# A change to a kernel

A Trainium2 kernel in raw Bass. Each change is traced through the code before it is run; then its result is given, and at the end why.

## The inputs

From the reference program:

~~~python
D_MODEL = 1024
BATCH = 1
SEQ = 512
DEPTH = 2
HEAD_DIM = 64
ROPE_DIMS = HEAD_DIM // 4
ROPE_THETA = 500000.0
Q_BLOCK = 128
CONV_W = 3
CONV_WIDTH = 512
DIFF_HEADS = 4
DIFF_V_DIM = 2 * HEAD_DIM
NSA_HEADS = 8
NSA_GROUPS = 2
NSA_HPG = NSA_HEADS // NSA_GROUPS
CMP_BLOCK = 32
CMP_STRIDE = 16
SEL_BLOCK = 64
SEL_TOPK = 16
N_LOCAL_SEL = 2
WINDOW = 512
PHI_HIDDEN = 128
BRANCH_WIDTH = 512
N_BRANCHES = 3
D_FF = 2816
ALPHA = (2 * DEPTH) ** 0.25
BETA = (8 * DEPTH) ** -0.25
LN_EPS = 1e-5
NEG = -1e30
BIG = 1e30
COL_SIZES = (CONV_WIDTH, CONV_WIDTH, CONV_WIDTH,
             DIFF_HEADS * 2 * HEAD_DIM, DIFF_HEADS * 2 * HEAD_DIM, DIFF_HEADS * DIFF_V_DIM,
             NSA_HEADS * HEAD_DIM, 6 * NSA_GROUPS * HEAD_DIM, N_BRANCHES * NSA_HEADS,
             N_BRANCHES * D_MODEL)
D_IN = sum(COL_SIZES)
SPLIT_POINTS = tuple(int(c) for c in np.cumsum(COL_SIZES)[:-1])
N_MIXERS = 2
N_A_LAYERS = (DEPTH + 1) // 2
N_B_LAYERS = DEPTH // 2
RMS_EPS = 1e-6
def setup_inputs(seed=0):
    out = dict(first_inputs(seed))
    for name, value in second_inputs(seed + 1).items():
        if name != "x":
            out[name + "_2"] = value
    return out
def setup_inputs(seed=0):
    import zlib
    import numpy as np
    out = dict(_drawn_inputs(seed))
    spreads = {}
    factors = {'diff_lambda': 2.957,
     'diff_subln': 6.569,
     'ffn_conv_b': 3.234,
     'a_gate_b_2': 8.0,
     'b_w1_2': 8.0,
     'b_w2_2': 8.0,
     'b_a0_2': 3.055,
     'b_a1_2': 3.023,
     'b_a2_2': 3.154,
     'b_gn_b_2': 8.0,
     'nsa_cmp_pos': 4.416,
     'a_conv_b_2': 3.256,
     'a_b_out_2': 3.48}
    for name, (base, spread) in spreads.items():
        noise = np.random.default_rng([zlib.crc32(name.encode()), seed]).standard_normal(out[name].shape)
        drawn = base * np.exp(spread * noise) if base else spread * noise
        out[name] = __import__('jax').numpy.asarray(drawn.astype(out[name].dtype))
    for name, factor in factors.items():
        out[name] = (out[name] * factor).astype(out[name].dtype)
    return out
~~~

## The kernel

This version passes the check below. Parts that the changes do not touch are left out, as marked.

~~~python
import concourse.bass as bass
from concourse import mybir
from concourse.alu_op_type import AluOpType as ALU
from contextlib import ExitStack
import math
import numpy as np
F32 = mybir.dt.float32
F32R = mybir.dt.float32r
ACT = mybir.ActivationFunctionType
AXX = mybir.AxisListType.X
P = 128
S = 512
D = 1024
KT = D // P
ST = S // P
DEPTH = 2
HD = 64
# ... lines 18 to 22 left out
NCMP = (S - CMP_BLOCK) // CMP_STRIDE + 1
DFF = 2816
FT = DFF // P
# ... lines 26 to 28 left out
SCALE = HD ** -0.5
RING = 4
CHUNK = 8 * P
# ... lines 32 to 42 left out
Z_AB, Z_AC, Z_AV, Z_DQ, Z_DK, Z_NQ, Z_KC, Z_VC, Z_KS, Z_KW = 0, 4, 8, 12, 16, 20, 24, 25, 26, 27
# ... lines 44 to 48 left out
ROPE_HALF = 8
VSG_N = 2 * P + 3 * NH
PCOL = {}
# ... lines 52 to 66 left out
MH, MT = 4, 2
# ... lines 68 to 72 left out
K0 = math.exp(-0.5)
RC = S // P
QU = 4
CH = 64
NC = S // CH
RU = NC * KT // QU
U_WO = 3
SUB = 32
C_LRU_IN, C_LRU_GATE, C_LRU_OUT = 16, 4, 8
C_RKV, C_LORA, C_RWO = 24, 4, 8
# ... lines 83 to 95 left out
B_LORA = B_RWKV + KT
B_V = B_LORA + C_LORA
B_R = B_V + KT
B_RWO = B_R + KT
# ... lines 100 to 108 left out
SRC = {n: KT * i for i, n in enumerate(("lru_in", "lru_out", "q0", "o0", "up0", "rwo", "q1", "o1", "up1"))}
# ... lines 110 to 152 left out
def build(nc, a, out, stop=None):
    ctx = ExitStack()
    with ctx:
# ... lines 156 to 159 left out
        ps = ctx.enter_context(nc.psum_tensor("ps", [P, 8, 512], F32))
        def both(name, shape):
# ... lines 162 to 172 left out
        AH = over("source_hi", 8, KT, F32R)
        XH, XHF = AH, AH.bitcast(F32)
        Z = over("Z", 16, 28)
        PROB, PT = Z[:, 0:8, :], Z[:, 8:12, :]
        Y, YL = over("Y", 44, 12), over("Y_lo", 44, 12, F32R)
        SCR = Y[:, 4:12, :]
        PAIR = [over(f"PAIR{b}", 56 + 4 * b, RING) for b in range(2)]
# ... lines 180 to 184 left out
        SWAP = over("SWAP", 68, 2)
# ... lines 186 to 190 left out
        RS = sb("RS", [P, S])
# ... lines 192 to 199 left out
        N, NL = over("N", 56, KT), over("N_lo", 56, KT, F32R)
# ... lines 201 to 210 left out
        SOLVE_TMP = nc.alloc_sbuf_tensor_at("SOLVE_TMP", [P, 2 * P], F32, offset=const_base)
        GSIG = sb("GSIG", [P, ST, 3, NH])
        CST = sb("CST", [P, NCST])
        PAR = sb("PAR", [P, NPAR])
# ... lines 215 to 219 left out
        AM = sb("AM", [P, 2, 4, 4])
# ... lines 221 to 223 left out
        def cst(name):
            c, n = CCOL[name]
            return CST[:, c:c + n]
# ... lines 227 to 237 left out
        zc = sem("zc")
# ... lines 239 to 291 left out
        SPARE = RHF[:].rearrange("p j (e s) -> p (j e) s", e=2)
        VSGF = VSG[:].rearrange("p t n -> p (t n)")
        CSF = CS[:].rearrange("p t h n -> p (t h n)")
        cos0 = CCOL["cos"][0]
# ... lines 296 to 302 stand in the diff
        SOLVE = Z[:, 24:28, :].rearrange("p k s -> p (k s)").rearrange("p (i s t) -> p i s t", i=2, s=SUB)
        DIAG = [t.rearrange("p (e n t) -> p e n t", e=2, n=KT)[:, e]
                for t in (VSGF[:, 0:S], VSGF[:, S:2 * S], LEF[:, 0:S], LEF[:, S:2 * S]) for e in range(2)]
        BLOCKS = [Y[:, 8, i * QU * SUB:(i + 1) * QU * SUB].rearrange("p (q t) -> p q t", q=QU) for i in range(4)]
        ZI = CSF[:, 2 * QU * HD:2 * QU * HD + QU * SUB].rearrange("p (q t) -> p q t", q=QU)
        XT0 = CSF[:, 2 * QU * HD + QU * SUB:3 * QU * HD + QU * SUB]
        PU = RS[:].rearrange("p (a q i) -> p a q i", a=2, q=QU)
        YTOK = [SPARE[:, 6, i * QU * HD:(i + 1) * QU * HD].rearrange("p (q i) -> p q i", q=QU) for i in range(2)]
        YSQ = SPARE[:, 7, 0:QU * HD].rearrange("p (q i) -> p q i", q=QU)
        GN1, GN2, GN3 = [SPARE[:, 7, QU * HD + i * QU:QU * HD + i * QU + QU] for i in range(3)]
        TMP = [RS[:], over("TMP", 72, 1)[:, 0, :]]
        LANES = []
        for L in range(2):
            if L == 0:
                g1, g2, bktok, vtok, xt = Y[:, 11, :], TMP[1], Y[:, 9, :], SOLVE_TMP[:, 0:QU * HD], XT0
            else:
# ... lines 319 to 337 stand in the diff
        def cst2(name, i=0, n=None):
            c, m = C2COL[name]
            return CST2[:, c + i:c + (m if n is None else i + n)]
# ... lines 341 to 344 left out
        t_ready = sem("t_ready")
# ... lines 346 to 353 left out
        GB = sb("GB", [P, KT])
# ... lines 355 to 358 left out
        MEM_FACTOR, MEM_FACTOR_T = SOLVE_TMP[:, 0:S2], MS[:, 0, 0:2]
# ... lines 360 to 371 left out
        m_sc, m_max, m_exp, m_p, m_tr, m_pt, m_o = [sem(f"m_{k}") for k in ("sc", "max", "exp", "p", "tr", "pt", "o")]
# ... lines 373 to 377 left out
        rkv = sem("rkv")
        lora = sem("lora")
        lw = sem("lw")
        la = sem("la")
        kk = {k: sem(f"kk_{k}") for k in ("sum", "root", "cast", "done")}
        cum = sem("cum")
        rw = {k: sem(f"rw_{k}") for k in (
            "lora_a", "g2", "exp", "hat", "gram", "ext", "cut", "out0", "out1", "in", "solved", "back", "diag", "r", "prod", "bonus", "bv", "bias",
# ... lines 386 to 392 stand in the diff
        @block.sync
        def _(sp):
# ... lines 395 to 400 left out
            sp.dma_start(CST[:], a["cst"]).then_inc(cst_in, 16)
            sp.dma_start(PAR2[:], a["par2"]).then_inc(par2_in, 16)
# ... lines 403 to 413 left out
        def _(pe):
# ... lines 415 to 600 left out
                    ins = nc.tensor.transpose(ps[:, 6, kv * NB:kv * NB + NB], HB[:, kv, :], cst("ident")[0:NB, 0:NB])
# ... lines 602 to 625 left out
                        ins = nc.tensor.transpose(ps[0:NCMP, 4 + h // 4, (h % 4) * P:(h % 4) * P + P], CS[:, qi, h, :], cst("ident"))
# ... lines 627 to 656 left out
                            ins = nc.tensor.transpose(ps[:, 4 + c, t * P:t * P + P], YB[:, t, c, :], cst("ident"))
# ... lines 658 to 734 left out
            def gemm(first, tiles, hi, lo, free, base, src, bank=0, event=None, before=None, skewed=False, second=None, third=None, lanes=RING - 1, late=None):
                done = 0
                if src is not None:
                    first_quad(n_split(first), bank, hi, lo, src_lo, src, 1, (free, base), lanes, before, skewed, late)
                    done = 1
                if second is not None:
                    second()
                if event is not None:
                    other = (bank + RING) % 8
                    for j in range(RING):
                        if j == 1:
                            pe.wait_ge(in_add, IN_AT[event] + 1)
                            mm(ps[:, other + 3, :], cst("mean"), SQX[:, 0, :], start=True, stop=True).then_inc(rms_var, 1)
                        if j == 3:
                            pe.wait_ge(rms_std, event + 1)
                        product(n_split(first) + RING + j, j, other + j, hi, lo)
                    done = 2
                    if tiles > 2 * RING:
                        for j in range(RING):
                            pe.wait_ge(free, base + RING + j + 1)
                            product(n_split(first) + 2 * RING + j, j, bank + j, hi, lo)
                        done = 3
                if third is not None:
                    third()
                if tiles > done * RING:
                    with pe.Fori(done, tiles // RING) as i:
                        for j in range(RING):
                            pe.wait_ge(free, i * RING + (base + j + 1))
                            product(i * RING + (n_split(first) + j), j, bank + j, hi, lo)
# ... lines 764 to 885 left out
            def rkv_tile(first, n, turn, src):
                c = first + n
                pe.wait_ge(rkv, turn + 1)
                arrived(c // RING, c % RING)
                for k in range(KT):
                    ins = mm(ps[:, c % 4, :], w(c % RING, k), src[k], start=(k == 0), stop=(k == KT - 1))
                ins.then_inc(used, 1)
# ... lines 893 to 899 stand in the diff
                    for e in range(2):
                        own = b * 32 + 2 * n + e
                        ins = mm(ps[e * HD:e * HD + HD, bank, b * P:b * P + P], cst("ident")[:, own:own + 1].to_broadcast([P, HD]), ROWS,
                                 start=True, stop=True)
                return ins
            for k in range(KT):
                pe.wait_ge(mix, k + 1)
                for n in range(RING):
                    if k == 0:
                        pe.wait_ge(rkv, n + 1)
# ... lines 910 to 928 left out
                ins = mm(ps[:, 6, :], w(1, k), MIX[1][k], start=(k == 0), stop=(k == KT - 1))
            ins.then_inc(used, 1)
# ... lines 931 to 937 stand in the diff
            def lora_tiles(first, end):
                for n in range(first, end):
                    if n >= 3:
                        pe.wait_ge(lw, n - 2)
                        pe.wait_ge(la, 3 + n - 2)
# ... lines 943 to 945 left out
            def value_tile(n, first=0, end=KT):
                c = B_V + n
                if first == 0:
                    pe.wait_ge(rkv, KT + n + 1)
# ... lines 950 to 961 left out
            pe.wait_ge(rw["g2"], 1)
# ... lines 963 to 965 left out
            pe.wait_ge(la, 3 + KT)
            pe.wait_ge(kk["root"], 2)
            def kk_cast(n):
# ... lines 969 to 984 stand in the diff
            value_tile(1)
            kk_cast(2)
# ... lines 987 to 1015 left out
            for n in range(KT):
                c = B_R + n
                if n < RING:
                    pe.wait_ge(rkv, 2 * KT + n + 1)
# ... lines 1020 to 1029 left out
            pe.wait_ge(rw["bv"], KT)
            pe.wait_ge(rw["ext"], KT)
            def unit(u):
                c, L = u // 2, u % 2
# ... lines 1034 to 1057 stand in the diff
                    pe.wait_ge(rw["out"], u - 2)
                grams(BH, u, DECAY).then_inc(rw["g1"], 1)
            def key_grams(u):
                pe.wait_ge(rw["tok"], u + 1)
                grams(KH, u, KEY).then_inc(rw["g2g"], 1)
            def blocks_below(u):
                B, n0, t, c = unit(u)
                pe.wait_ge(rw["g1m"], u + 1)
# ... lines 1066 to 1072 stand in the diff
                B, n0, t, c = unit(u)
                pe.wait_ge(rw["xd"], u + 1)
                pe.wait_ge(rw["zc"], u + 1)
                for q in range(QU):
                    for b in (0, HD):
                        ins = mm(OFF[b:b + SUB, q * SUB:q * SUB + SUB], ZI[b + SUB:b + HD, q, :],
                                 B["xd"][b + SUB:b + HD, q, :], start=True, stop=True)
                ins.then_inc(rw["xt1"], 1)
            def key_parts(u):
                B, n0, t, c = unit(u)
# ... lines 1083 to 1090 stand in the diff
                B, n0, t, c = unit(u)
# ... lines 1092 to 1136 stand in the diff
            warm(7, 2, CST2)
            blocks_below(0)
            key_grams(0)
            inverse(0)
            key_parts(0)
# ... lines 1142 to 1149 stand in the diff
                if after:
                    decay_grams(u + 1)
                outputs(u)
                if after:
# ... lines 1154 to 1164 stand in the diff
                 late=lambda: pe.wait_ge(rw["out"], RU - 1))
            rms_out(8)
            tail(1)
        @block.scalar
        def _(act):
# ... lines 1170 to 1178 left out
            def round_run(quad, before):
                act.wait_ge(used, before)
# ... lines 1181 to 1230 left out
            for l in range(DEPTH):
# ... lines 1232 to 1239 left out
                def pairs(g):
# ... lines 1241 to 1246 left out
                    for h in (0, HD):
                        for a in (0, ROPE_HALF):
                            src, dst = h + a, h + ROPE_HALF - a
# ... lines 1250 to 1294 left out
                def exps(u, m):
# ... lines 1296 to 1300 left out
                    ins = av(PROB[:, (u % 2) * 4 + m, 0:W], ps[:, m, 0:W], ACT.Exp, bias=AM[:, u % 2, 1, m:m + 1],
                             scale=SCALE, accum_out=AM[:, u % 2, 2, m:m + 1])
                    if m % 2:
                        ins.then_inc(at_exp, 1)
                def gate(g):
                    act.wait_ge(used, C + B_MERGE + g + 1)
                    av(GATES[g], ps[:, 7, :], ACT.Tanh, scale=0.5).then_inc(sg, 1)
                    ahead(Q + (B_MERGE + g) // RING, g % RING)
# ... lines 1309 to 1451 left out
            def tail(l):
# ... lines 1453 to 1456 left out
                def values_copied(half):
                    for t in range(2):
                        av(MV[:, t, half * 512:half * 512 + 512], ps[:, 6 - 2 * half + t, :], ACT.Copy,
                           scale=MEM_FACTOR_T[:, t:t + 1]).then_inc(mv, 1)
# ... lines 1461 to 1476 left out
                def exps(qi):
# ... lines 1478 to 1480 left out
                    for h in range(MH):
                        ins = av(MP[:, qi % 2, h, :], ps[:, 2 * (qi % 2) + h // 2, (h % 2) * S2:(h % 2) * S2 + S2], ACT.Exp,
                                 bias=AM[:, qi % 2, 1, h:h + 1], scale=(MT * P) ** -0.5, accum_out=AM[:, qi % 2, 2, h:h + 1])
# ... lines 1484 to 1581 left out
            def lru_gates(c):
                act.wait_ge(used, B_LRU + C_LRU_IN + c + 1)
                for b in range(4):
                    n = (c // 2) * 4 + b
                    av((T if c % 2 else Y)[:, n, :], ps[:, 4 * ((c + 1) % 2) + b, :], ACT.Sigmoid,
                       bias=par2("gate_b", (c % 2) * KT + n, 1)).then_inc(lru_gate, 1)
# ... lines 1588 to 1619 left out
            act.dma_start(CST2[:, 0:NCST2], a["cst2"]).then_inc(cst2_in, 16)
            for n in range(KT):
                act.wait_ge(xr2, 3 * KT + n + 1)
                av(SQX[:, n, :], X[:, n, :], ACT.Square).then_inc(rms_sq, 1)
            root(7, 0)
            act.wait_ge(mq, 8)
            act.dma_start(D3, KEYS1).then_inc(keys_moved, 16)
# ... lines 1627 to 1635 stand in the diff
            av(TW, ps[0:HD, 4, :], ACT.Tanh).then_inc(la, 1)
            act.wait_ge(used, B_LORA + 1)
            av(TA_, ps[HD:P, 5, :], ACT.Copy).then_inc(la, 1)
            act.wait_ge(used, B_LORA + 2)
            av(TG, ps[:, 6, :], ACT.Sigmoid).then_inc(la, 1)
# ... lines 1641 to 1644 left out
            for n in range(KT):
                act.wait_ge(lora, 2 + n)
                av(N[:, n, :], ps[:, 1 + n % 3, :], ACT.Sigmoid, bias=par2("w0", n, 1)).then_inc(lw, 1)
                if n < KT - 1:
# ... lines 1649 to 1668 stand in the diff
                    act.wait_ge(rw[f"out{n % 2}"], n // 2 * 16)
                for h in range(2):
                    for b in range(P // SUB):
                        rows = slice(b * SUB, b * SUB + SUB)
# ... lines 1673 to 1679 stand in the diff
                for j in range(2):
# ... lines 1681 to 1687 stand in the diff
                values(n)
                if n + 4 < KT:
# ... lines 1690 to 1693 left out
            act.wait_ge(rw["in"], RC * 16)
# ... lines 1695 to 1699 left out
            def diagonals(i):
# ... lines 1701 to 1703 left out
                for c in range(NC):
                    for h in range(2):
                        act.dma_start(DIAG[c][h * HD:h * HD + HD, QU * i:QU * i + QU, :],
                                      D2[i, c // 2, :, h, c % 2 * CH:c % 2 * CH + CH].rearrange("n p t -> p n t")).then_inc(rw["diag"], 16)
            def bias(n):
                act.wait_ge(rw["bv"], n + 1)
                av(N[:, n, :], N[:, n, :], ACT.Identity, bias=par2("gn_b", n, 1)).then_inc(rw["bias"], 1)
# ... lines 1711 to 1717 left out
            def unit(u):
                c, L = u // 2, u % 2
                return LANES[L], QU * L, slice(c * CH, c * CH + CH)
# ... lines 1721 to 1735 stand in the diff
                x = OFF.rearrange("p (q j) -> p q j", q=QU)
                for b in (0, HD):
                    ins = av(B["xt"][b:b + SUB, :, SUB:HD], x[b:b + SUB], ACT.Copy)
                ins.then_inc(rw["xt1c"], 1)
            def right_copied(u):
                B, n0, t = unit(u)
                act.wait_ge(rw["p"], u + 1)
                av(PU[:, 0].rearrange("p (b q) i -> p b (q i)", b=2), RIGHT, ACT.Copy).then_inc(rw["pt"], 1)
            def solution_copied(u):
                B, n0, t = unit(u)
                act.wait_ge(rw["ut"], u + 1)
                av(PU[:, 1].rearrange("p (b q) i -> p b (q i)", b=2), SOL, ACT.Copy).then_inc(rw["utc"], 1)
# ... lines 1748 to 1754 stand in the diff
            def output_root(u):
                act.wait_ge(rw["var"], u + 1)
                av(GN3, GN2, ACT.Sqrt, bias=par2("gn_eps"), scale=1.0 / HD).then_inc(rw["root"], 1)
# ... lines 1758 to 1764 stand in the diff
                    ins.then_inc(src_hi, QU)
            tokens_copied(0)
            below_copied(0)
            inverse_copied(0)
            for u in range(RU):
                after = u + 1 < RU
# ... lines 1771 to 1781 stand in the diff
                if U_WO <= u < U_WO + RING - 1:
                    round_chunk(B_RWO // RING, u - U_WO)
                output_copied(u)
                if after:
# ... lines 1786 to 1801 left out
        def _(dve):
            v = nc.vector
            tt, ts, stt = v.tensor_tensor, v.tensor_scalar, v.scalar_tensor_tensor
# ... lines 1805 to 1928 left out
            v.tensor_copy(MASK[:, 0:P], cst("ident"))
            v.tensor_copy(MASK[:, P:2 * P], cst("maskneg")).then_inc(const_r, 1)
            for l in range(DEPTH):
# ... lines 1932 to 1955 left out
                def turn(g):
                    first, r0, parts = ROPE_GROUPS[g]
                    dve.wait_ge(rot[g % 2], (l * 2 + g // 2 + 1) * 64)
                    for a, b in parts:
                        pair, z = PAIR[g % 2][:, a:b, :], Z[:, first + a:first + b, :]
# ... lines 1961 to 2285 left out
            for half in range(2):
# ... lines 2287 to 2297 left out
                for n0 in (4 * half, 4 * half + 2):
                    pair = (n0, n0 + 1)
# ... lines 2300 to 2343 left out
            def decay(n):
# ... lines 2345 to 2351 left out
                tt(N[:, n, :].rearrange("p (c t) -> p c t", c=NC), t4, t4[:, :, CH // 2 - 1:CH // 2].to_broadcast([P, NC, CH]),
                   ALU.subtract).then_inc(cum, 1)
# ... lines 2354 to 2357 left out
            decay(0)
            decay(1)
# ... lines 2360 to 2389 stand in the diff
                    if s == 0:
                        v.memset(m.rearrange("p s t -> p (s t)")[:, ::SUB + 1], 1.0)
                        dve.drain()
                    rows, cols = SUB - 1 - s, s + 1
                    t = SOLVE_TMP[:, 0:rows * cols].rearrange("p (t r) -> p t r", t=rows)
# ... lines 2395 to 2402 left out
            dve.wait_ge(rw["in"], RC * 16)
# ... lines 2404 to 2413 left out
            def unit(u):
                c, L = u // 2, u % 2
# ... lines 2416 to 2421 left out
            def blocks_turned(u):
                B, n0, t, c = unit(u)
                dve.wait_ge(rw["x0"], u + 1)
                if u >= 2:
                    dve.wait_ge(rw["xt1"], u - 1)
                    dve.wait_ge(rw["xtd"], u - 1)
                v.transpose(B["xd"].rearrange("p q t -> p (q t)"), B["x0"].rearrange("p q t -> p (q t)")).then_inc(rw["xd"], 1)
            def per_head(t):
                return t.unsqueeze(2).to_broadcast([P, QU, HD])
            def centered(u):
                y = YTOK[u % 2]
                dve.wait_ge(rw["yc"], u + 1)
                v.tensor_reduce(GN1, y, AXX, ALU.add)
                dve.drain()
                stt(y, per_head(GN1), -1.0 / HD, y, ALU.mult, ALU.add).then_inc(rw["center"], 1)
# ... lines 2437 to 2439 left out
            def normed(u):
# ... lines 2441 to 2444 left out
                tt(y, y, per_head(GN3), ALU.mult).then_inc(rw["yn"], 1)
            def gated(u):
# ... lines 2447 to 2467 stand in the diff
                B, n0, t, c = unit(u)
                dve.wait_ge(rw["s"], u + 1)
                st = STATE[:, n0:n0 + QU, :]
                tt(st.rearrange("p (b q) i -> p b q i", b=2), NEXT.rearrange("p b (q i) -> p b q i", q=2),
                   B["sh"].rearrange("p (b q) i -> p b q i", b=2), ALU.add)
                dve.drain()
                tt(B["sh"], st, MID[:, 2, n0:n0 + QU, c:c + 1].to_broadcast([P, QU, HD]), ALU.mult).then_inc(rw["sh"], 1)
            tt(MID[:, 2, :, 0:NC - 1], MID[:, 2, :, 0:NC - 1], MID[:, 1, :, 1:NC], ALU.mult)
            masked(0, DECAY, "g1", "mask1", "g1", "g1m")
            blocks_turned(0)
            masked(0, KEY, "g2g", "mask2", "g2", "g2m")
# ... lines 2479 to 2492 stand in the diff
                    masked(u + 1, DECAY, "g1", "mask1", "g1", "g1m")
                if u >= 1:
                    normed(u - 1)
                if u < 2 * (NC - 1):
                    state(u)
                if after:
# ... lines 2499 to 2504 stand in the diff
            gated(RU - 2)
            centered(RU - 1)
            output_low(RU - 2)
            variance(RU - 1)
            normed(RU - 1)
# ... lines 2510 to 2515 left out
        def _(pool):
            def remainder(split, j):
                pool.wait_ge(w_hi, split + 1)
                nc.gpsimd.tensor_tensor(RL[:, j, :], ring[:, j, :], RH[:, j, :].bitcast(F32), ALU.subtract).then_inc(w_lo, 1)
# ... lines 2520 to 2539 left out
            for u in range(RU):
# ... lines 2541 to 2557 left out
                for b in range(P // SUB):
                    rows, at = slice(b * SUB, b * SUB + SUB), b % 2 * SUB
                    ins = nc.gpsimd.tensor_copy(B["xt"][rows, :, at:at + SUB], B["xd"][rows])
# ... lines 2561 to 2617 left out
def second_weights(i):
    lin = lambda w: _chunks(_blocks(w, KT))
    zeros = lambda n: np.zeros((n, P, CHUNK), np.float32)
    def rows(w):
# ... lines 2622 to 2629 left out
    gate = i["a_gate_w_2"][0].reshape(2, 2, 2, 2, P, 2, P).transpose(1, 0, 4, 2, 5, 3, 6).reshape(4, P, CHUNK)
# ... lines 2631 to 2649 left out
def second_constants():
# ... lines 2651 to 2654 left out
    part = {
        "mask1": np.concatenate([r % CH <= t, np.ones((P, CH))], axis=1), "mask2": np.concatenate([r % CH <= t, r % CH < t], axis=1),
        "upper": r % SUB < b, "lower": r % SUB >= b, "reset": np.tile((np.arange(S) % CH != 0)[None], (P, 1)),
# ... lines 2658 to 2661 left out
def constants():
# ... lines 2663 to 2667 left out
    for h in range(2):
        for d in range(8):
            a0, a1 = h * HD + d, h * HD + 8 + d
# ... lines 2671 to 2699 left out
~~~

## The check

Each version is built for the chip and then run in the instruction-level simulator with its race detector on. The run must end, and the outputs must be finite and agree with the reference within bounds. A version can fail by a data race, a semaphore race, a deadlock, NaN or inf, wrong values, a read of memory that it has not written, or a refusal by the build. The simulator fills memory that was never written with NaN and refuses most reads of bytes that still belong to an earlier tile.

## Change 1, to the kernel above

~~~diff
--- before.py
+++ after.py
@@ -296,7 +296,15 @@
         MIX = [[T[:, n, :] for n in range(KT)], [SPARE[:, n, :] for n in range(KT)]]
         TW, TA_, TG = Y[0:HD, 8, :], Y[HD:P, 8, :], Y[:, 10, :]
         AR = over("AR", 8, 2 * KT).rearrange("p (a n) s -> p a n s", a=2)
-        BH, KH, VH = Y[:, 0:KT, :], Z[:, 8:16, :], Z[:, 16:24, :]
+        TURNING = [t.rearrange("p n s -> p (n s)").rearrange("p (l i c x) -> p l i c x", l=2, i=2, c=NC)
+                   for t in (Y[:, 0:KT, :], Z[:, 8:16, :], Z[:, 16:24, :])]
+        BH, KH, VH = [[t[:, n // QU, n % 2, :, n % QU // 2 * CH:n % QU // 2 * CH + CH] for n in range(KT)] for t in TURNING]
+        def by_chunk(x):
+            return x.rearrange("p (c t) -> p c t", c=NC)
+        def four_heads(x):
+            return x.rearrange("p (b i) t -> p b i t", b=2)
+        def normed_out(L, c):
+            return TURNING[0][:, L, :, c, :].rearrange("p i (b t) -> p b i t", b=2)
         G2W = CST[:, cos0:cos0 + D]
         LEF = LE[:].rearrange("p a b c t -> p (a b c t)")
         STAGE = Y[:, 11, :].rearrange("p (i c h t) -> p i c h t", i=2, c=RC, h=2)
@@ -319,19 +327,21 @@
                 g1, g2, bktok, vtok, xt = Z[:, 24, :], Z[:, 25, :], Z[:, 26, :], Z[:, 27, 0:QU * HD], Z[:, 27, QU * HD:2 * QU * HD]
             LANES.append(dict(
                 g1=g1.rearrange("p (q a t) -> p q a t", q=QU, a=2), g2=g2.rearrange("p (q a t) -> p q a t", q=QU, a=2),
-                bktok=bktok.rearrange("p (b a q c) -> p b a q c", b=2, a=2, q=QU // 2),
-                vtok=vtok.rearrange("p (q c) -> p q c", q=QU), xt=xt.rearrange("p (q t) -> p q t", q=QU),
+                bktok=bktok.rearrange("p (a i e c) -> p a i e c", a=2, i=QU // 2, e=2),
+                vtok=vtok.rearrange("p (i e c) -> p i e c", i=QU // 2, e=2), xt=xt.rearrange("p (q t) -> p q t", q=QU),
                 x0=BLOCKS[L], xd=BLOCKS[2 + L],
                 sh=CSF[:, L * QU * HD:(L + 1) * QU * HD].rearrange("p (q i) -> p q i", q=QU)))
         ROWS = VSGF[:, 0:P]
         STATE = PAR[:, 0:KT * HD].rearrange("p (n i) -> p n i", n=KT)
         def twin(first, lo, hi):
             return ps[:, first:first + 2, lo:hi]
-        TOK_BK, TOK_V, KEY = twin(0, 0, 2 * P), twin(0, 2 * P, 3 * P), twin(0, 0, 2 * P)
-        DECAY, BELOW, OFF = twin(2, 0, 2 * P), ps[:, 2, 3 * P:4 * P], ps[:, 3, 3 * P:4 * P]
+        TOK_BK, TOK_V, KEY = twin(0, 0, 2 * P), ps[:, 0, 2 * P:4 * P], twin(0, 0, 2 * P)
+        DECAY, BELOW, OFF = twin(2, 0, 2 * P), ps[:, 2, 3 * P:4 * P], ps[:, 2, 2 * P:3 * P]
         RIGHT, SOL, NEXT, OUTP = twin(4, 0, P), twin(4, P, 2 * P), twin(4, 2 * P, 3 * P), twin(6, 0, P)
         def turned_at(u):
-            return (twin(4, 2 * P, 3 * P), twin(4, 3 * P, 4 * P)) if u == RU - 1 else (twin(2, 0, P), twin(2, P, 2 * P))
+            bank, lo = (4, 0) if u == RU - 1 else (3, 0)
+            both = ps[:, bank, lo:lo + 4 * P].rearrange("p (y q t) -> p y q t", y=2, q=QU)
+            return both[:, 0], both[:, 1]
         def par2(name, i=0, n=None):
             c, m = P2COL[name]
             return PAR2[:, c + i:c + (m if n is None else i + n)]
@@ -386,7 +396,7 @@
             "tr", "tok", "g1", "g1m", "x0", "xd", "xtd", "g2g", "g2m", "z", "zc", "xt1", "xt1c", "sh", "p", "pt", "ut", "utc",
             "kp",
             "y", "yc", "center", "sq", "var", "root", "yn", "yt", "out", "hi", "s")}
-        D1 = nc.dram_tensor("diag_in", (KT, RC, 2, P, SUB), F32).ap()
+        D1 = nc.dram_tensor("diag_in", (2, QU // 2, RC, 2, 2, P, SUB), F32).ap()
         D2 = nc.dram_tensor("diag_out", (2, RC, KT // 2, 2, P, SUB), F32).ap()
         D3 = nc.dram_tensor("mem_keys", (P, KT, S2), F32).ap()
         block = ctx.enter_context(nc.Block())
@@ -893,7 +903,7 @@
             def head_sums(bank, n, src):
                 o = NHR - 2 - 2 * n
                 for b in range(ST):
-                    ins = mm(ps[b * 32:b * 32 + 32, bank, 0:P], cst2("sel", o, 32), src[:, b * P:b * P + P], start=(n == 0), stop=(n == KT - 1))
+                    ins = mm(ps[b * 32:b * 32 + 32, bank, 0:P].rearrange("p (c t) -> p c t", c=2), cst2("sel", o, 32), src[:, 2 * b:2 * b + 2, :], start=(n == 0), stop=(n == KT - 1))
                 return ins
             def head_cast(bank, n):
                 for b in range(ST):
@@ -931,7 +941,7 @@
             pe.wait_ge(cst2_in, 16)
             for n in range(KT):
                 pe.wait_ge(rkv, 4 + n + 1)
-                ins = head_sums(7, n, VH[:, n, :])
+                ins = head_sums(7, n, VH[n])
             ins.then_inc(kk["sum"], 1)
             arrived(QL, 2)
             pe.wait_ge(la, 3)
@@ -969,16 +979,15 @@
                 if n >= 2:
                     pe.wait_ge(kk["done"], n - 1)
                 head_cast(4 + n % 2, n).then_inc(kk["cast"], 1)
-            def crossed(n):
-                return n % QU // 2
             def diagonal_grams(n):
                 pe.wait_ge(rw["hat"], n + 1)
                 if n >= 1:
                     pe.wait_ge(rw["ext"], n)
-                for c in range(RC):
+                for c in range(NC):
+                    own, t = slice(c % 2 * HD, c % 2 * HD + HD), slice(c * CH, c * CH + CH)
                     for h in range(2):
-                        rows, t = slice(h * HD, h * HD + HD), slice(c * P, c * P + P)
-                        ins = mm(ps[:, 6 + (h ^ crossed(n)), t], BH[rows, n, t], AR[rows, 1, n, t], start=True, stop=True)
+                        rows = slice(h * HD, h * HD + HD)
+                        ins = mm(ps[own, 6 + h, t], BH[n][rows, c, :], AR[rows, 1, n, t], start=True, stop=True)
                 ins.then_inc(rw["gram"], 1)
             kk_cast(0)
             kk_cast(1)
@@ -1034,24 +1043,21 @@
                 return LANES[L], QU * L, slice(c * CH, c * CH + CH), c
             def heads(first=0, end=QU // 2):
                 for i in range(first, end):
-                    for b in range(2):
-                        for h in (0, HD):
-                            k = h ^ HD * b
-                            yield 2 * b + i, b, i, slice(h, h + HD), slice(k, k + HD)
+                    for e, b in ((0, 0), (1, 1), (1, 0), (0, 1)):
+                        yield i, e, b, slice(e * HD, e * HD + HD), slice(b * HD, b * HD + HD)
             def turn_tokens(u):
                 B, n0, t, c = unit(u)
-                for e, src in enumerate((BH, KH)):
-                    for q, b, i, rows, own in heads():
-                        ins = mm(TOK_BK[own, b, (e * 2 + i) * HD:(e * 2 + i) * HD + HD], src[rows, n0 + q, t], cst("ident")[rows, rows],
-                                 start=True, stop=True)
-                for q, b, i, rows, own in heads():
-                    ins = mm(TOK_V[own, b, i * HD:i * HD + HD], VH[rows, n0 + q, t], cst("ident")[rows, rows], start=True, stop=True)
+                for i in range(QU // 2):
+                    x = slice(i * P, i * P + P)
+                    for src, dst in zip(TURNING, (TOK_BK[:, 0, x], TOK_BK[:, 1, x], TOK_V[:, x])):
+                        ins = nc.tensor.transpose(dst, src[:, u % 2, i, c, :], cst("ident"))
                 ins.then_inc(rw["tr"], 1)
             def grams(src, u, dst):
                 B, n0, t, c = unit(u)
-                for q, b, i, rows, own in heads():
-                    ins = mm(dst[own, b, i * 2 * CH:i * 2 * CH + 2 * CH].rearrange("p (a t) -> p a t", a=2), src[rows, n0 + q, t],
-                             AR[rows, :, n0 + q, t], start=True, stop=True)
+                for i, e, b, rows, own in heads():
+                    n = n0 + 2 * b + i
+                    ins = mm(dst[own, e, i * 2 * CH:i * 2 * CH + 2 * CH].rearrange("p (a t) -> p a t", a=2), src[n][rows, c, :],
+                             AR[rows, :, n, t], start=True, stop=True)
                 return ins
             def decay_grams(u):
                 if u >= 3:
@@ -1066,7 +1072,7 @@
                 pe.wait_ge(rw["x0"], u + 1)
                 for q in range(QU):
                     for b in (0, HD):
-                        ins = mm(BELOW[b + SUB:b + HD, q * SUB:q * SUB + SUB], B["g1"][b:b + SUB, q, 1, SUB:HD],
+                        ins = mm(BELOW[b + SUB:b + HD, q * SUB:q * SUB + SUB], B["g1"][b:b + SUB, 2 * (q % 2) + q // 2, 1, SUB:HD],
                                  B["x0"][b:b + SUB, q, :], start=True, stop=True)
                 ins.then_inc(rw["z"], 1)
             def inverse(u):
@@ -1083,8 +1089,8 @@
                 pe.wait_ge(rw["g2m"], u + 1)
                 pe.wait_ge(rw["yc"], u)
                 for a, dst in ((1, RIGHT), (0, OUTP)):
-                    for q, b, i, rows, own in heads():
-                        ins = mm(dst[own, b, i * HD:i * HD + HD], B["g2"][own, q, a, :], B["vtok"][own, q, :],
+                    for i, e, b, rows, own in heads():
+                        ins = mm(dst[own, e, i * HD:i * HD + HD], B["g2"][own, 2 * e + i, a, :], B["vtok"][own, i, e, :],
                                  start=(i == 0), stop=False)
                 ins.then_inc(rw["kp"], 1)
             def state_parts(u):
@@ -1092,45 +1098,48 @@
                 pe.wait_ge(rw["kp"], u + 1)
                 if c >= 1:
                     pe.wait_ge(rw["sh"], u - 1)
-                for q, b, i, rows, own in heads():
-                    mm(RIGHT[own, b, i * HD:i * HD + HD], AR[rows, 1, n0 + q, t], B["sh"][rows, q, :], start=False,
+                for i, e, b, rows, own in heads():
+                    mm(RIGHT[own, e, i * HD:i * HD + HD], AR[rows, 1, n0 + 2 * b + i, t], B["sh"][rows, 2 * b + i, :], start=False,
                        stop=(i == QU // 2 - 1))
-                for q, b, i, rows, own in heads():
-                    ins = mm(OUTP[own, b, i * HD:i * HD + HD], AR[rows, 0, n0 + q, t], B["sh"][rows, q, :], start=False, stop=False)
+                for i, e, b, rows, own in heads():
+                    ins = mm(OUTP[own, e, i * HD:i * HD + HD], AR[rows, 0, n0 + 2 * b + i, t], B["sh"][rows, 2 * b + i, :],
+                             start=False, stop=False)
                 ins.then_inc(rw["p"], 1)
             def solution(u):
                 B, n0, t, c = unit(u)
                 pe.wait_ge(rw["xt1c"], u + 1)
                 pe.wait_ge(rw["xtd"], u + 1)
                 pe.wait_ge(rw["pt"], u + 1)
-                for q, b, i, rows, own in heads():
-                    ins = mm(SOL[own, b, i * HD:i * HD + HD], B["xt"][own, q, :], PU[own, 0, q, :], start=True, stop=True)
+                for i, e, b, rows, own in heads():
+                    ins = mm(SOL[own, e, i * HD:i * HD + HD], B["xt"][own, 2 * i + e, :], PU[own, 0, 2 * e + i, :], start=True, stop=True)
                 ins.then_inc(rw["ut"], 1)
             def outputs(u):
                 B, n0, t, c = unit(u)
                 pe.wait_ge(rw["utc"], u + 1)
-                for q, b, i, rows, own in heads():
-                    ins = mm(OUTP[own, b, i * HD:i * HD + HD], B["g1"][own, q, 0, :], PU[own, 1, q, :], start=False, stop=(i == QU // 2 - 1))
+                for i, e, b, rows, own in heads():
+                    ins = mm(OUTP[own, e, i * HD:i * HD + HD], B["g1"][own, 2 * e + i, 0, :], PU[own, 1, 2 * e + i, :], start=False,
+                             stop=(i == QU // 2 - 1))
                 ins.then_inc(rw["y"], 1)
                 if c < NC - 1:
                     for pair in (0, 1):
-                        for q, b, i, rows, own in heads(pair, pair + 1):
-                            mm(NEXT[rows, b, i * HD:i * HD + HD], B["bktok"][own, b, 0, i, :], PU[own, 1, q, :], start=True, stop=False)
-                        for q, b, i, rows, own in heads(pair, pair + 1):
-                            ins = mm(NEXT[rows, b, i * HD:i * HD + HD], B["bktok"][own, b, 1, i, :], B["vtok"][own, q, :], start=False, stop=True)
+                        for i, e, b, rows, own in heads(pair, pair + 1):
+                            mm(NEXT[rows, b, i * HD:i * HD + HD], B["bktok"][own, 0, i, e, :], PU[own, 1, 2 * e + i, :], start=True, stop=False)
+                        for i, e, b, rows, own in heads(pair, pair + 1):
+                            ins = mm(NEXT[rows, b, i * HD:i * HD + HD], B["bktok"][own, 1, i, e, :], B["vtok"][own, i, e, :], start=False, stop=True)
                     ins.then_inc(rw["s"], 1)
             def turn_output(u):
+                pe.wait_ge(rw["yn"], u + 1)
+                TURNED = turned_at(u)[0]
+                for i in range(QU // 2):
+                    ins = nc.tensor.transpose(TURNED[:, i::QU // 2, :], YTOK[u % 2][:, 2 * i:2 * i + 2, :].rearrange("p e x -> p (e x)"), cst("ident"))
+                ins.then_inc(rw["yt"], 1)
+            def gate(u):
                 B, n0, t, c = unit(u)
-                pe.wait_ge(rw["yn"], u + 1)
-                pe.wait_ge(rw["xt1c"], min(u + 3, RU))
-                TURNED, GATED = turned_at(u)
-                for q, b, i, rows, own in heads():
-                    mm(TURNED[rows, b, i * HD:i * HD + HD], YTOK[u % 2][own, q, :], cst("ident")[own, own], start=True, stop=True)
+                GATED = turned_at(u)[1]
+                if u >= 1:
+                    pe.wait_ge(rw["out"], u)
                 for q in range(QU):
-                    for h in (0, HD):
-                        ins = mm(GATED[h:h + HD, q // 2, q % 2 * CH:q % 2 * CH + CH], G2W[:, (n0 + q) * P + h:(n0 + q) * P + h + HD], TG[:, t],
-                                 start=True, stop=True)
-                ins.then_inc(rw["yt"], 1)
+                    mm(GATED[:, q, :], G2W[:, (n0 + q) * P:(n0 + q) * P + P], TG[:, t], start=True, stop=True)
             pe.wait_ge(rw["r"], KT)
             turn_tokens(0)
             decay_grams(0)
@@ -1142,8 +1151,6 @@
             for u in range(RU):
                 after = u + 1 < RU
                 state_parts(u)
-                if u >= 2:
-                    turn_output(u - 2)
                 if after:
                     turn_tokens(u + 1)
                 solution(u)
@@ -1154,11 +1161,15 @@
                     blocks_below(u + 1)
                     key_grams(u + 1)
                     inverse(u + 1)
+                if u >= 1:
+                    gate(u - 1)
+                    turn_output(u - 1)
+                if after:
                     key_parts(u + 1)
-            turn_output(RU - 2)
             pe.wait_ge(rw["yc"], RU - 1)
             warm(0, 2)
             def last_turned():
+                gate(RU - 1)
                 turn_output(RU - 1)
                 warm(6, 2)
             gemm(B_RWO, C_RWO, AH, YL, t_ready, 32, SRC["rwo"], before=(QU, last_turned), skewed=True,
@@ -1627,9 +1638,9 @@
             for n in range(KT):
                 act.wait_ge(used, B_RWKV + n + 1)
                 o = ps[:, n % RING, :]
-                av(KH[:, n, :], o, ACT.Copy)
+                av(KH[n], by_chunk(o), ACT.Copy)
                 av(AR[:, 1, n, :], o, ACT.Copy, scale=par2("k_k", n, 1))
-                av(VH[:, n, :], o, ACT.Square, scale=par2("k_k", n, 1)).then_inc(rkv, 1)
+                av(VH[n], by_chunk(o), ACT.Square, scale=par2("k_k", n, 1)).then_inc(rkv, 1)
             act.wait_ge(landed[3], B_LORA // RING * 16 + 16)
             av(G2W, ring[:, 3, :], ACT.Copy).then_inc(rw["g2"], 1)
             act.wait_ge(lora, 1)
@@ -1649,20 +1660,20 @@
                     act.wait_ge(rw["lora_a"], n + 1)
                 else:
                     act.wait_ge(used, B_LORA + 3)
-                av(Y[:, n, :], ps[:, 4 + n % 3, :], ACT.Sigmoid, bias=par2("a0", n, 1)).then_inc(la, 1)
+                av(BH[n], by_chunk(ps[:, 4 + n % 3, :]), ACT.Sigmoid, bias=par2("a0", n, 1)).then_inc(la, 1)
             def exps(n):
                 act.wait_ge(cum, n + 1)
                 av(MID[:, 0, n, :], MID[:, 0, n, :], ACT.Exp, scale=K0)
                 av(MID[:, 1:3, n, :], MID[:, 1:3, n, :], ACT.Exp, scale=-K0)
-                av(VH[:, n, :], N[:, n, :], ACT.Exp, scale=K0)
+                av(VH[n], by_chunk(N[:, n, :]), ACT.Exp, scale=K0)
                 av(N[:, n, :], N[:, n, :], ACT.Exp, scale=-K0)
                 if n >= 2:
                     act.wait_ge(rw["hat"], n - 1)
-                av(Y[:, 8 + n % 2, :], Y[:, n, :], ACT.Identity, scale=par2("k_a", n, 1), bias=GB[:, n:n + 1]).then_inc(rw["exp"], 1)
+                av(by_chunk(Y[:, 8 + n % 2, :]), BH[n], ACT.Identity, scale=par2("k_a", n, 1), bias=GB[:, n:n + 1]).then_inc(rw["exp"], 1)
             def values(n):
                 act.wait_ge(used, B_V + n + 1)
                 act.wait_ge(rw["hat"], n + 1)
-                av(VH[:, n, :], ps[:, (B_V + n) % 4, :], ACT.Copy).then_inc(rkv, 1)
+                av(VH[n], by_chunk(ps[:, (B_V + n) % 4, :]), ACT.Copy).then_inc(rkv, 1)
             def diagonal(n):
                 act.wait_ge(rw["gram"], n + 1)
                 if n >= 2:
@@ -1673,7 +1684,8 @@
                         ins = av(STAGE[rows, n % 2, :, h, :], ps[rows, 6 + h, :].rearrange("p (c t) -> p c t", c=RC)[:, :, rows], ACT.Copy)
                 ins.then_inc(rw["ext"], 1)
                 act.wait_ge(rw["cut"], n + 1)
-                act.dma_start(D1[n].rearrange("c h p t -> p (c h) t"), STAGE[:, n % 2].rearrange("p c h t -> p (c h) t")).then_inc(rw[f"out{n % 2}"], 16)
+                g, b, i = n // QU, n % QU // 2, n % 2
+                act.dma_start(D1[g, i, :, :, b].rearrange("c e p t -> p (c e) t"), STAGE[:, n % 2].rearrange("p c e t -> p (c e) t")).then_inc(rw[f"out{n % 2}"], 16)
             act.wait_ge(la, 3 + KT)
             act.wait_ge(keys_moved, 16)
             def solve_in(i):
@@ -1681,7 +1693,7 @@
                     act.wait_ge(rw[f"out{j}"], (i + 1) * KT // 4 * 16)
                 for c in range(RC):
                     act.dma_start(SOLVE[c * P // RC:(c + 1) * P // RC, i].rearrange("p s t -> p (s t)"),
-                                  D1[4 * i:4 * i + 4, c].rearrange("n h (b s) t -> n (h b) (s t)", b=P // SUB)).then_inc(rw["in"], 16)
+                                  D1[i, :, c].rearrange("i e b (k s) t -> i (e b k) (s t)", k=P // SUB)).then_inc(rw["in"], 16)
             for n in range(4):
                 exps(n)
             for n in range(KT):
@@ -1721,15 +1733,12 @@
             def tokens_copied(u):
                 B, n0, t = unit(u)
                 act.wait_ge(rw["tr"], u + 1)
-                av(B["bktok"].rearrange("p b a q c -> p b (a q c)"), TOK_BK, ACT.Copy)
-                av(B["vtok"].rearrange("p (b q) c -> p b (q c)", b=2), TOK_V, ACT.Copy).then_inc(rw["tok"], 1)
+                av(B["bktok"].rearrange("p a i e c -> p a (i e c)"), TOK_BK, ACT.Copy)
+                av(B["vtok"].rearrange("p i e c -> p (i e c)"), TOK_V, ACT.Copy).then_inc(rw["tok"], 1)
             def below_copied(u):
                 B, n0, t = unit(u)
                 act.wait_ge(rw["z"], u + 1)
-                for b in (0, HD):
-                    rows = slice(b + SUB, b + HD)
-                    ins = av(ZI[rows].rearrange("p q j -> p (q j)"), BELOW[rows], ACT.Copy)
-                ins.then_inc(rw["zc"], 1)
+                av(ZI.rearrange("p q j -> p (q j)"), BELOW, ACT.Copy).then_inc(rw["zc"], 1)
             def inverse_copied(u):
                 B, n0, t = unit(u)
                 act.wait_ge(rw["xt1"], u + 1)
@@ -1748,7 +1757,7 @@
             def output_copied(u):
                 B, n0, t = unit(u)
                 act.wait_ge(rw["y"], u + 1)
-                av(YTOK[u % 2].rearrange("p (b q) i -> p b (q i)", b=2), OUTP, ACT.Copy).then_inc(rw["yc"], 1)
+                av(YTOK[u % 2].rearrange("p (i e) x -> p e i x", e=2), OUTP.rearrange("p e (i x) -> p e i x", i=2), ACT.Copy).then_inc(rw["yc"], 1)
             def output_squared(u):
                 act.wait_ge(rw["center"], u + 1)
                 av(YSQ, YTOK[u % 2], ACT.Square).then_inc(rw["sq"], 1)
@@ -1758,7 +1767,7 @@
             def output_high(u):
                 B, n0, t = unit(u)
                 act.wait_ge(rw["out"], u + 1)
-                ins = av(AH[:, n0:n0 + QU, t], BH[:, n0:n0 + QU, t], ACT.Copy)
+                ins = av(four_heads(AH[:, n0:n0 + QU, t]), normed_out(u % 2, u // 2), ACT.Copy)
                 if u < 2 * (NC - 1):
                     ins.then_inc(rw["hi"], 1)
                 else:
@@ -1771,11 +1780,11 @@
                 right_copied(u)
                 if u >= 1:
                     output_squared(u - 1)
-                if after:
-                    tokens_copied(u + 1)
                 solution_copied(u)
                 if u >= 1:
                     output_root(u - 1)
+                if after:
+                    tokens_copied(u + 1)
                 if u in (1, 2):
                     bias(2 * u + 2)
                     bias(2 * u + 3)
@@ -2360,30 +2369,30 @@
             for n in range(KT):
                 if n + 2 < KT:
                     decay(n + 2)
-                k, a, b = KH[:, n, :], AR[:, 1, n, :], BH[:, n, :]
+                k, a, b = KH[n], AR[:, 1, n, :], BH[n]
                 dve.wait_ge(kk["cast"], n + 1)
                 tt(a, a, ps[:, 4 + n % 2, :], ALU.mult).then_inc(kk["done"], 1)
                 dve.wait_ge(rw["exp"], n + 1)
-                tt(k, k, Y[:, 8 + n % 2, :], ALU.mult)
+                tt(k, k, by_chunk(Y[:, 8 + n % 2, :]), ALU.mult)
                 dve.drain()
-                tt(b, b, a, ALU.mult)
-                tt(k, k, VH[:, n, :], ALU.mult)
+                tt(b, b, by_chunk(a), ALU.mult)
+                tt(k, k, VH[n], ALU.mult)
                 dve.drain()
                 a4, e4 = [x.rearrange("p (c t) -> p c t", c=NC) for x in (a, N[:, n, :])]
                 stt(a4[:, :, 1:CH], a4[:, :, 1:CH], -1.0, e4[:, :, 0:CH - 1], ALU.mult, ALU.mult)
                 stt(a4[:, :, 0], a4[:, :, 0], -1.0, MID[:, 0, n, :], ALU.mult, ALU.mult)
-                tt(b, b, VH[:, n, :], ALU.mult).then_inc(rw["hat"], 1)
+                tt(b, b, VH[n], ALU.mult).then_inc(rw["hat"], 1)
             def r_hat(n):
                 dve.wait_ge(used, B_R + n + 1)
                 tt(AR[:, 0, n, :], ps[:, (B_R + n) % 4, :], N[:, n, :], ALU.mult).then_inc(rw["r"], 1)
                 dve.drain()
                 if n >= 2:
                     dve.wait_ge(rw["bonus"], n - 1)
-                stt(TMP[n % 2], AR[:, 0, n, :], par2("r_k", n, 1), KH[:, n, :], ALU.mult, ALU.mult).then_inc(rw["prod"], 1)
+                stt(by_chunk(TMP[n % 2]), by_chunk(AR[:, 0, n, :]), par2("r_k", n, 1), KH[n], ALU.mult, ALU.mult).then_inc(rw["prod"], 1)
             def bonus_value(n):
                 dve.wait_ge(rkv, 4 + KT + n + 1)
                 dve.wait_ge(rw["bonus"], n + 1)
-                tt(N[:, n, :], VH[:, n, :], ps[:, 4 + n % 2, :], ALU.mult).then_inc(rw["bv"], 1)
+                tt(by_chunk(N[:, n, :]), VH[n], by_chunk(ps[:, 4 + n % 2, :]), ALU.mult).then_inc(rw["bv"], 1)
             def solve(i, first, end):
                 m = SOLVE[:, i]
                 for s in range(first, end):
@@ -2447,21 +2456,20 @@
                 B, n0, t, c = unit(u)
                 dve.wait_ge(rw["bias"], n0 + QU)
                 dve.wait_ge(rw["yt"], u + 1)
-                y, g = [x.rearrange("p b (q t) -> p b q t", q=2) for x in turned_at(u)]
-                out = BH[:, n0:n0 + QU, t]
-                four = out.rearrange("p (b q) t -> p b q t", b=2)
-                tt(four, y, par2("gn_g", n0, QU).unsqueeze(2).to_broadcast([P, QU, CH]).rearrange("p (b q) t -> p b q t", b=2), ALU.mult)
+                y, g = [four_heads(x) for x in turned_at(u)]
+                out = normed_out(u % 2, c)
+                tt(out, y, four_heads(par2("gn_g", n0, QU).unsqueeze(2).to_broadcast([P, QU, CH])), ALU.mult)
                 dve.drain()
-                tt(out, out, N[:, n0:n0 + QU, t], ALU.add)
+                tt(out, out, four_heads(N[:, n0:n0 + QU, t]), ALU.add)
                 dve.drain()
-                tt(four, four, g, ALU.mult).then_inc(rw["out"], 1)
+                tt(out, out, g, ALU.mult).then_inc(rw["out"], 1)
             def output_low(u):
                 B, n0, t, c = unit(u)
                 if c < NC - 1:
                     dve.wait_ge(rw["hi"], u + 1)
                 else:
                     dve.wait_ge(src_hi, HI0 + SRC["rwo"] + n0 + QU)
-                ins = tt(YL[:, n0:n0 + QU, t], BH[:, n0:n0 + QU, t], XHF[:, n0:n0 + QU, t], ALU.subtract)
+                ins = tt(four_heads(YL[:, n0:n0 + QU, t]), normed_out(u % 2, c), four_heads(XHF[:, n0:n0 + QU, t]), ALU.subtract)
                 if c == NC - 1:
                     ins.then_inc(src_lo, QU)
             def state(u):
@@ -2479,14 +2487,12 @@
             blocks_turned(1)
             for u in range(RU):
                 after = u + 1 < RU
-                if u >= 1:
-                    centered(u - 1)
-                if u + 2 < RU:
-                    blocks_turned(u + 2)
                 if u >= 2:
                     gated(u - 2)
                 if u >= 1:
                     variance(u - 1)
+                if u + 2 < RU:
+                    blocks_turned(u + 2)
                 if after:
                     if u == 0:
                         dve.wait_ge(rw["back"], 32)
@@ -2499,6 +2505,8 @@
                     masked(u + 1, KEY, "g2g", "mask2", "g2", "g2m")
                 if u >= 2:
                     output_low(u - 2)
+                if after:
+                    centered(u)
                 if U_WO <= u < U_WO + RING - 1:
                     dve.wait_ge(w_hi, n_split(B_RWO) + u - U_WO + 1)
                     tt(RL[:, u - U_WO, :], ring[:, u - U_WO, :], RH[:, u - U_WO, :].bitcast(F32), ALU.subtract).then_inc(w_lo, 1)
~~~

### Trace

1. Hunks, in order.
 - Views: `BH, KH, VH` become lists of [P,8,64] slices over `TURNING`, laid out (l i c x). New helpers are `by_chunk`, `four_heads`, `normed_out`.
 - Lanes and PSUM: `bktok`, `vtok` reordered. `TOK_V` goes to bank 0, `OFF` to bank 2. `turned_at` takes all of bank 3, or bank 4 for the last unit.
 - `D1` gets seven dims.
 - PE: `head_sums`, `diagonal_grams` (64x64 per chunk), `heads` (i,e,b), transposes in `turn_tokens` and `turn_output`, a separate `gate`, a moved `turn_output`.
 - ACT: chunked operands, whole-partition `below_copied`, new DMA patterns, later `tokens_copied`.
 - DVE: chunked operands, `gated`, `output_low`, moved `centered` and `blocks_turned`.

2. Layout. `TURNING` has 2·2·8·128 = 4096 columns, equal to 8·512. `BH[n]` takes l=n//4, i=n%2 and half b=(n%4)//2, so n = 4l+2b+i. n=0 gives (0,0,0), n=3 gives (0,1,1), n=7 gives (1,1,1). The slices are disjoint, and the printed elementwise users pair them with `by_chunk`, [P,8,64] both sides. Uses of the whole regions in left-out lines are not visible.

3. `turn_tokens`: `src[:, u % 2, i, c, :]` is [P(e d), 128(b t)], so its transpose has partitions (b t) and columns (e d). At i=1 it lands in columns 128:256 of bank 0, bank 1 or `TOK_V`. `bktok` as (a i e c) is 512 columns, `vtok` 256. Readers use `B["bktok"][own, 0, i, e, :]` with own = b. Indices agree.

4. Head order. `grams` writes bank e, column block i, so `g1` is indexed 2e+i; `outputs` reads 2e+i. `RIGHT` and `SOL` are copied flat into `PU`, also 2e+i. `NEXT[rows, b, i*HD...]` has partitions e, bank b, hence n0+2b+i, which is `STATE`'s order.

5. `solution` reads `B["xt"][own, 2 * i + e, :]`, not 2e+i. Is that wrong? `D1[g, i, :, :, b]` stores (g,i,c,e,b,p,t). `solve_in` fills 32 partitions per c as (i, e, b, k): 2·2·2·4 = 32. If the left-out write to `D2` keeps partition order, its (n,h,block) is ((i,e), b, k). `DIAG` puts h on the partition half and n on the index, giving half b and index 2i+e. `blocks_below` converts with `2 * (q % 2) + q // 2`: q=1 (i=0,e=1) reads 2, which is 2e+i. The two orders are deliberate and consistent.

6. `diagonal_grams`: chunk c goes to partitions (c%2)·64, columns c·64. Extraction reads 32x32 diagonals of each 128 block. Partitions 0:32 need columns 0:32 of the even chunk; partitions 96:128 need 96:128, inside the odd chunk. The now unwritten cross-chunk squares are not read.

7. `below_copied` reads all 128 partitions of `BELOW`, though `blocks_below` writes only 32:64 and 96:128. Are the others NaN? `rkv_tile` wrote `ps[:, c % 4, :]`, all of bank 2, much earlier, so they are stale but finite, and older than the `z` increment on PE's ordered stream. `inverse` reads only `ZI[b + SUB:b + HD]`.

8. Accumulation. `key_parts` uses `start=(i == 0)`. The PSUM page of the Trainium skill says such a matmul clears bits for the whole bank over the written quadrants. (e, own) is one bank and half; i=0 clears, i=1 finds clear bits and overwrites. `state_parts` follows with no start in banks 4 to 7 between, since it is PE's next call after `key_parts`. `outputs` then adds in 6 and 7; `solution`'s start hits only 4 and 5, after `RIGHT` was complete. `NEXT` starts and finishes one i before the other i starts.

9. Bank 3 reuse. At u=1, PE does `decay_grams(2)`, then `blocks_below(2)` waits g1m 3, so DVE has read `DECAY`; then gate(0) and turn_output(0). At u=2, `decay_grams(3)` waits out 1, so gated(0) has read bank 3. For u=8, `decay_grams(9)` waits out 7, which is gated(6), whose turning was at u=7. At u=15, gate(14) waits out 14. gate(15) waits out 15 and writes bank 4, where `SOL` was released by utc 16 and `state` ended at u=13. Ordered.

10. Bank 2: can PE write it while ACT reads `OFF` or `BELOW`? `inverse` waits zc, so `BELOW` has been read. The next writer, `decay_grams`, follows `solution`, which waits xt1c. The removed xt1c wait in `turn_output` guarded the old `OFF` in bank 3; `OFF` is now in bank 2, away from the turned output. Banks 0 and 1: `key_grams` waits tok, `turn_tokens` follows key_parts' g2m wait. Banks 4 and 5: `state(u)` precedes the KEY mask on DVE, so g2m covers `NEXT` before `key_parts` writes `RIGHT`.

11. Deadlock, at u=8. PE's turn_output(7) needs yn 8. That needs root 8 (ACT, after solution_copied(8)), var 8, sq 8 and center 8; `centered(7)` ran at the end of DVE trip 7. Trip 8's `centered(8)` waits yc 9, which needs `output_copied(8)`. Between `solution_copied(8)` and it, ACT needs only var 8 and tr 10, both earlier. PE's key_grams(9) precedes turn_output(7), so the KEY mask is not held by it. `blocks_turned(10)` asks xt1 9, inverse(8) of PE trip 7; its x0 comes from partly left-out Pool code. First trip: `gated` and `variance` are skipped. Last trip: `centered(15)` is skipped inside and run after the loop. No printed cycle.

12. Small buffers. `output_copied(u)` overwrites `YTOK[u%2]`; its y wait follows turn_output(u-2) on PE. `YSQ` for u-1 is written after center u, after variance(u-2) on DVE. `GN3` is rewritten after var u, after normed(u-2). `gated` overwrites BH of its own unit, whose transposes and grams precede yt on PE. Its drains remain between dependent operations.

13. Operand rules. `normed_out` has three free dims (b,i,t); `y` and `g` enter in separate operations, one PSUM input each. `turn_output` writes `TURNED[:, i::QU // 2, :]`, [P,2,64], against a 128-wide transpose: sizes agree, order (b t) gives q = i+2b, and fp32 steps are whole words. `head_sums` reshapes its output to match [P,2,64]. Whether the builder wants equal ranks for a transpose is not printed, and the Trainium skill does not say.

14. Weighing: nothing printed leads to a fault. The riskiest new access is the whole bank-3 turned output over `DECAY`. It is closed before by `blocks_below`'s `rw["g1m"]` wait and after by `pe.wait_ge(rw["out"], u - 2)` in `decay_grams`. Residual doubt lies in the transpose rank and left-out users of the relaid regions. The forecast is a pass.

Verdict before the run: it passes the check (chance of passing: 77 in 100).

### Result

The version read memory that it had not written, or went out of bounds.

~~~text
RuntimeError: Attempt to read data for sbuf tensor Y_55 (id: 15) accessed memory that's potentially conflicting with
  - Y_lo_56 (line 169, 
~~~

## Trying a fix

The message names a read of `Y` that meets bytes belonging to `Y_lo`, the tensor behind `YL`; both are placed by `over` at slot 44. It is cut after "line 169, ", so neither the reader nor the full range is shown. `output_low(0)`, in DVE trip 2, writes `YL[:, n0:n0 + QU, t]`, flat columns n*512 to n*512+63 for n = 0 to 3. The new `TURNING` puts a unit at l*2048 + i*1024 + c*128. Columns 512 to 575 and 1536 to 1599 are therefore chunk 4's `BH`, which `turn_tokens(8)` reads later. The old `BH[:, n0:n0 + QU, t]` shared only its own unit's bytes. The low part can go to storage laid out by head and time that dies unit by unit. `AR[:, 1]`, slots 16 to 23, is exactly that and keeps the gemm's operand shape. `AH` over `AR[:, 0]` has no such slip.

~~~diff
--- before.py
+++ after.py
@@ -297,4 +297,5 @@
         TW, TA_, TG = Y[0:HD, 8, :], Y[HD:P, 8, :], Y[:, 10, :]
         AR = over("AR", 8, 2 * KT).rearrange("p (a n) s -> p a n s", a=2)
+        RWO_LO = over("RWO_lo", 8 + KT, KT, F32R)
         TURNING = [t.rearrange("p n s -> p (n s)").rearrange("p (l i c x) -> p l i c x", l=2, i=2, c=NC)
                    for t in (Y[:, 0:KT, :], Z[:, 8:16, :], Z[:, 16:24, :])]
@@ -1173,5 +1174,5 @@
                 turn_output(RU - 1)
                 warm(6, 2)
-            gemm(B_RWO, C_RWO, AH, YL, t_ready, 32, SRC["rwo"], before=(QU, last_turned), skewed=True,
+            gemm(B_RWO, C_RWO, AH, RWO_LO, t_ready, 32, SRC["rwo"], before=(QU, last_turned), skewed=True,
                  late=lambda: pe.wait_ge(rw["out"], RU - 1))
             rms_out(8)
@@ -2470,5 +2471,5 @@
                 else:
                     dve.wait_ge(src_hi, HI0 + SRC["rwo"] + n0 + QU)
-                ins = tt(four_heads(YL[:, n0:n0 + QU, t]), normed_out(u % 2, c), four_heads(XHF[:, n0:n0 + QU, t]), ALU.subtract)
+                ins = tt(four_heads(RWO_LO[:, n0:n0 + QU, t]), normed_out(u % 2, c), four_heads(XHF[:, n0:n0 + QU, t]), ALU.subtract)
                 if c == NC - 1:
                     ins.then_inc(src_lo, QU)
~~~

Each `output_low(u)` now overwrites only `AR[:, 1]` of its own unit, whose grams and `state_parts` precede the `yt` and `out` increments it depends on. `Y` keeps the later chunks intact, and no space is added. The risk is a left-out write to slots 16 to 23 before the output gemm finishes, or a later fault that the early stop hid, such as wrong values from the new head order. The counts and waits are unchanged, so a pass is more likely than not. Chance of passing: 77 in 100.

The patched version passed the check.

The pass confirms that moving the low part to slots 16 to 23 ends the conflict and leaves the outputs within bounds; the patched version was not run on a chip. It cures the fault: `output_low` no longer writes over waiting `BH` data, and no wait is added. The relaid operands and moved calls are kept. It ties slots 16 to 23 up until the output `gemm` has read them. The three edits were tested only together.

## Why change 1 failed

Two names placed on one offset must agree on which bytes are finished. The rule comes from the placement of the two views and from the simulator's refusal of bytes that another tensor has since written.

Before the change both views used the plain layout. The write then covered exactly the bytes that the same instruction read, those of a finished unit.

A chip would be harmed too (not run): unit 8 would read low-half remainders as its `BH` operand, and `gated(8)` would overwrite low halves that `gemm` needs.

The trace in hindsight. No step visited the write in `output_low`, although step 1 listed it. Step 2 called the slices disjoint, which holds only inside one view. It then left whole-region uses to unseen lines, while `tt(four_heads(YL[:, n0:n0 + QU, t]), normed_out(u % 2, c), ...)` is printed and mixes both layouts in one instruction.

On these bytes step 12 checked only that `gated` overwrites its own unit. It did not follow the remainder that `output_low` writes next. Working out the columns of n = 1 at u=0 under (l i c x) would have shown the overlap.

Step 14 put its doubt on the transpose rank and on left-out users, and ranked bank 3 as the riskiest access. Its statement that nothing printed leads to a fault is false. The patched version leaves the transposes and bank 3 as they were and passes. The bank-3 counts in step 9 hold on recount.

To carry over. When a buffer's layout is permuted, list every other name whose bytes overlap it. For each write through such a name, compute every unit's columns under the new layout, starting with the first unit. Check that they belong only to finished data, and that no later write through another name reaches them before their last read.
